# A change to a kernel

A Trainium2 kernel in raw Bass. Each change is traced through the code before it is run; then its result is given, and at the end why.

## The inputs

From the reference program:

~~~python
D_MODEL = 1024
BATCH = 1
SEQ = 512
DEPTH = 2
HEAD_DIM = 64
EPS = 1e-6
NEG_INF = -1e30
A_HEADS = 8
A_BRANCHES = ((128, 1), (512, 4), (2048, 16))
T5_BUCKETS = 32
T5_MAX_DIST = 1024
B_HEADS = 8
B_Q_RANK = 768
B_KV_RANK = 256
B_NOPE = 64
B_ROPE = 32
B_V = 64
ROPE_BASE = 10000.0
ATTN_BLOCK = 128
C_GROUPS = 8
C_GROUP_W = 64
C_CHUNK = 128
C_WIDTH = C_GROUPS * C_GROUP_W
D_HEADS = 8
GRID_W = 64
NA_ROWS = 8
NA_COLS = 16
FFN_HIDDEN = -(-8 * D_MODEL // (3 * 256)) * 256
A_WIDTH = A_HEADS * HEAD_DIM
D_WIDTH = D_HEADS * HEAD_DIM
EVEN_IN = 3 * A_WIDTH + B_Q_RANK + B_KV_RANK + B_ROPE
EVEN_MIX = A_WIDTH + B_HEADS * B_V
ODD_IN = 2 * C_WIDTH + 3 * D_WIDTH
ODD_MIX = C_WIDTH + D_WIDTH
N_EVEN = (DEPTH + 1) // 2
N_ODD = DEPTH // 2
DEPTH_2 = 1
HEAD_SIZE = 64
D_RWKV = D_MODEL
N_HEADS_RWKV = D_RWKV // HEAD_SIZE
DECAY_RANK = 64
AAA_RANK = 64
GATE_RANK = 128
VRES_RANK = 32
D_CONV = D_MODEL
CONV_WIDTH = 31
D_FF = 4 * D_MODEL
RMS_EPS = 1e-6
LN_EPS = 1e-5
DEPTH_3 = 1
def setup_inputs(seed=0):
    out = dict(first_inputs(seed))
    for name, value in second_inputs(seed + 1).items():
        if name != "x":
            out[name + "_2"] = value
    for name, value in third_inputs(seed + 2).items():
        if name != "x":
            out[name + "_3"] = value
    return out
def setup_inputs(seed=0):
    import zlib
    import numpy as np
    out = dict(_drawn_inputs(seed))
    spreads = {}
    factors = {'w_decay_up_2': 5.265,
     'k_k_2': 2.712,
     'gn_gain_2': 4.637,
     'gn_bias_2': 8.0,
     'conv_b_2': 8.0,
     'conv_ln_gain_2': 4.426,
     'conv_ln_bias_2': 8.0,
     'rel_bias_3': 6.65,
     'norm_mix_g_3': 3.576,
     'm_conv_w_3': 3.237,
     'm_conv_b_3': 200.0,
     'm_norm_g_3': 27.861,
     'da_lambda_3': 8.0,
     'da_norm_g_3': 25.915,
     'norm_ffn_g_3': 4.461,
     'ffn_conv_b_3': 4.79,
     'norm_ple_g_3': 200.0,
     'w_ple_gate_3': 28.744,
     'norm_final_g_3': 24.369,
     'p_3': 8.0,
     'w_ple_3': 8.0}
    for name, (base, spread) in spreads.items():
        noise = np.random.default_rng([zlib.crc32(name.encode()), seed]).standard_normal(out[name].shape)
        drawn = base * np.exp(spread * noise) if base else spread * noise
        out[name] = __import__('jax').numpy.asarray(drawn.astype(out[name].dtype))
    for name, factor in factors.items():
        out[name] = (out[name] * factor).astype(out[name].dtype)
    return out
~~~

## The kernel

This version passes the check below. Parts that the changes do not touch are left out, as marked.

~~~python
import math
from contextlib import ExitStack
import numpy as np
import concourse.bass as bass
from concourse import mybir
F32 = mybir.dt.float32
F32R = mybir.dt.float32r
ACT = mybir.ActivationFunctionType
ALU = mybir.AluOpType
AX = mybir.AxisListType.X
P = 128
S = 512
ST = S // P
# ... lines 14 to 28 left out
class Count:
    def __init__(self, nc, ctx, name, step=1, credit=8):
        self.sem = ctx.enter_context(nc.semaphore(name))
        self.step, self.credit = step, credit
        self.base = credit * step
    def done(self, n):
        return (n + 1) * self.step + self.base
    def freed(self, n, depth):
        return (n + 1 - depth) * self.step + self.base
    def advance(self, n):
        self.base += n * self.step
# ... lines 40 to 98 left out
def build(nc, a, out, scratch, stop=None):
    top = ExitStack()
    with top:
        counts = []
        def sem(name, step=1, credit=0):
# ... lines 104 to 139 left out
        scored = sem("scored")
        maxed = sem("maxed", credit=8)
        exped = sem("exped", credit=8)
        weighed = sem("weighed", credit=8)
        pturned = sem("pturned", credit=8)
        pcopied = sem("pcopied", credit=8)
        mixed = sem("mixed", credit=8)
        outdone = sem("outdone", credit=8)
        copied_act, copied_dve = pcopied, weighed
        consts_made = sem("consts_made")
        pool_did = sem("pool_did")
# ... lines 151 to 195 left out
        bank = [top.enter_context(nc.psum_tensor(f"bank{i}", [P, S], F32)) for i in range(8)]
# ... lines 197 to 235 left out
        def tail_on_act(act, n, gain, both=None):
# ... lines 237 to 249 left out
        def tail_on_pool(pool, both=None):
# ... lines 251 to 273 left out
        def project(g, lo, hi=None, src=None, cut_here=(), scalar=None, vector=None, kts=None, group=1, tiles=None, mode="ch", cols=None,
# ... lines 275 to 295 left out
            first = [j < 2 if outer else j % group == 0 for j in range(n)]
# ... lines 297 to 305 left out
            pairs = ((n - 3) // 2 if early else (n - 2) // 2) if looped else 0
# ... lines 307 to 678 left out
        def pair_attention(ops, v_of, out_of, probs, probs_t, factor, biased=None, band=None, staged_first=False, beneath=None, each_pair=None,
                           act_extra=None, dve_extra=None, band_here=None, masked=None):
            PAIRS, B = 4, 4
            N = PAIRS * B
            q_hi, k_hi, q_lo, k_lo = ops["parts"]
            with ExitStack() as ctx:
                negmax, den, recip = sb(ctx, "negmax", [P, 4]), sb(ctx, "den", [P, 2, 2 * B]), sb(ctx, "recip", [P, 2 * B])
                spread = sb(ctx, "spread_factor", [P, S])
                sc_ps, pt_ps, o_ps = bank[0:2] + bank[6:8], bank[2:4], bank[4:6]
                scores_left = maxed if band is not None else exped
                heads = [slice(0, 64), slice(64, 128)]
                with nc.Block() as block:
                    @block.tensor
                    def _(pe):
# ... lines 693 to 718 left out
                        def mix(s):
# ... lines 720 to 722 left out
                            if b == 0 and i >= 2:
                                pe.wait_ge(outdone.sem, outdone.done(i - 2))
# ... lines 725 to 730 left out
                            last.then_inc(mixed.sem, 1)
                        def turn_factor(i):
                            pe.wait_ge(factor_spread.sem, factor_spread.done(i))
                            if i >= 1:
                                pe.wait_ge(outdone.sem, outdone.done(i - 1))
# ... lines 736 to 751 left out
                    def _(dve):
                        def peak(s):
                            i, b = divmod(s, B)
                            for m in range(2):
                                u = 2 * s + m
                                c = u % 4
                                dve.wait_ge(scored.sem, scored.done(u))
                                dve.wait_ge(exped.sem, exped.freed(u, 4))
                                if band_here and b == 0 and m == 0:
                                    band_here(dve, i)
                                if band is not None:
                                    w0 = (3 - b) * P
                                    dve.tensor_tensor_reduce(biased[:, c, :], sc_ps[c][:], band(i, m)[:, w0:w0 + S], -1.0, 3.0e38,
                                                             ALU.add, ALU.min, negmax[:, c:c + 1]).then_inc(maxed.sem, 1)
                                else:
                                    dve.tensor_reduce(negmax[:, c:c + 1], sc_ps[c][:], AX, ALU.max, negate=True).then_inc(maxed.sem, 1)
                        def copy(s):
                            dve.wait_ge(pturned.sem, pturned.done(2 * s + 1))
                            dve.wait_ge(mixed.sem, mixed.freed(s, 2))
                            dve.tensor_copy(probs_t[:, (2 * s + 1) % 4, :], pt_ps[1][:]).then_inc(copied_dve.sem, 1)
                        def spread_factor(i):
                            dve.wait_ge(exped.sem, exped.done(2 * B * i + 2 * B - 1))
# ... lines 774 to 777 left out
                            dve.tensor_copy(spread[:].rearrange("p (u c) -> p u c", c=64), recip[:].unsqueeze(2).broadcast_to([P, 2 * B, 64])).then_inc(factor_spread.sem, 1)
                        def finish(i):
                            dve.wait_ge(mixed.sem, mixed.done(B * i + B - 1))
                            dve.wait_ge(factor_copied.sem, factor_copied.done(i))
                            if band is not None:
                                dve.tensor_tensor(in_tiles(out_of(i)), backward(o_ps[i % 2][:]), backward(factor[:, i % 2, :]), ALU.mult).then_inc(outdone.sem, 1)
                                return
                            dve.tensor_tensor(out_of(i), o_ps[i % 2][:], factor[:, i % 2, :], ALU.mult).then_inc(outdone.sem, 1)
# ... lines 786 to 810 left out
                    def _(act):
                        def expo(s):
                            i, b = divmod(s, B)
                            for m in range(2):
                                u = 2 * s + m
                                c = u % 4
                                act.wait_ge(maxed.sem, maxed.done(u))
                                act.wait_ge(pturned.sem, pturned.freed(u, 4))
                                act.activation(probs[:, c, :], biased[:, c, :] if band is not None else sc_ps[c][:], ACT.Exp, bias=negmax[:, c:c + 1],
                                               scale=1.0 if band is None else -1.0, accum_out=den[:, i % 2, 2 * b + m:2 * b + m + 1]).then_inc(exped.sem, 1)
                        def copy(s):
                            act.wait_ge(pturned.sem, pturned.done(2 * s))
                            act.wait_ge(mixed.sem, mixed.freed(s, 2))
                            act.activation(probs_t[:, 2 * s % 4, :], pt_ps[0][:], ACT.Copy).then_inc(copied_act.sem, 1)
                        def copy_factor(i):
                            act.wait_ge(factor_turned.sem, factor_turned.done(i))
                            if i >= 2:
                                act.wait_ge(outdone.sem, outdone.done(i - 2))
                            act.activation(factor[:, i % 2, :], o_ps[(i + 1) % 2][:], ACT.Copy).then_inc(factor_copied.sem, 1)
# ... lines 830 to 834 left out
                        for s in range(N):
                            i, b = divmod(s, B)
                            copy(s)
                            if b < 2 and i + 1 < PAIRS:
                                if i >= 1 and b == 0:
                                    act.wait_ge(scored.sem, scored.done(2 * B * i - 1))
# ... lines 841 to 857 left out
                for c in (scored, maxed, exped, pturned):
                    c.advance(2 * N)
                for c in (copied_act, copied_dve, mixed):
                    c.advance(N)
                for c in (factor_spread, factor_turned, factor_copied, outdone, staged):
                    c.advance(PAIRS)
                rounded.advance(2 * PAIRS)
        def causal_attention(pairs, v_of, vdim, store, band, ops, at, beneath, last_band, act_extra, dve_extra):
            U, AHEAD = 8, 2
            with ExitStack() as ctx:
                probs, probs_t, biased = at
                q_hi, k_hi, q_lo, k_lo = ops["parts"]
                heads = [slice(0, 64), slice(64, 128)]
# ... lines 871 to 876 stand in the diff
                    for i in range(pairs):
                        body(i, i == pairs - 1)
                def ahead(step, i, u, last):
                    if u + AHEAD < U:
                        step(i, u + AHEAD)
                    elif not last:
                        step(i + 1, u + AHEAD - U)
                with nc.Block() as block:
                    @block.tensor
                    def _(pe):
                        def score(i, b):
                            if b == 0:
                                pe.wait_ge(staged.sem, staged.done(i))
                            own = slice(b * P, (b + 1) * P)
                            pe.wait_ge(maxed.sem, maxed.freed(i * U + 2 * b + 1, 4))
                            for n, (q, k) in enumerate(((q_hi, k_hi), (q_lo, k_hi), (q_hi, k_lo))):
                                for m, hp in enumerate(heads):
                                    last = nc.tensor.matmul(sc_ps[(2 * b + m) % 4][:, 0:keys(2 * b)], q(i)[hp, own], k(i)[hp, 0:keys(2 * b)], start=n == 0, stop=n == 2)
                                    if n == 2:
                                        last.then_inc(scored.sem, 1)
                        def turn(i, u):
                            pe.wait_ge(exped.sem, exped.done(i * U + u))
                            pe.wait_ge(pcopied.sem, pcopied.freed(i * U + u, 2))
                            for t in range(keys(u) // P):
                                last = nc.tensor.transpose(pt_ps[u % 2][:, t * P:(t + 1) * P], probs[:, u % 4, t * P:(t + 1) * P], ident)
# ... lines 902 to 910 stand in the diff
                            for u in range(U):
                                if u % 2 == 0 and u // 2 + 1 < ST:
                                    score(i, u // 2 + 1)
# ... lines 914 to 918 left out
                            mix(i, U - 1)
# ... lines 920 to 922 left out
                    def _(dve):
                        def peak(i, u):
                            b = u % 2
                            dve.wait_ge(scored.sem, scored.done(i * U + u))
                            dve.wait_ge(exped.sem, exped.freed(i * U + u, 2))
                            if i == pairs - 1 and u == 0:
                                last_band(dve)
# ... lines 930 to 950 stand in the diff
                            peak(0, u)
                        over_pairs(dve, pair)
                    @block.scalar
                    def _(act):
                        def expo(i, u):
                            b = u % 2
                            act.wait_ge(maxed.sem, maxed.done(i * U + u))
                            act.wait_ge(pturned.sem, pturned.freed(i * U + u, 4))
                            act.activation(probs[:, u % 4, 0:keys(u)], biased[:, b, 0:keys(u)], ACT.Exp,
                                           bias=negmax[:, b:b + 1], scale=-1.0, accum_out=den[:, u:u + 1]).then_inc(exped.sem, 1)
                        def copy(i, u):
                            act.wait_ge(pturned.sem, pturned.done(i * U + u))
                            act.wait_ge(mixed.sem, mixed.freed(i * U + u, 2))
                            act.activation(probs_t[:, u % 2, 0:keys(u)], pt_ps[u % 2][:, 0:keys(u)], ACT.Copy).then_inc(pcopied.sem, 1)
                        def stage(i, n):
                            if i >= 2 and n == 0:
                                act.wait_ge(scored.sem, scored.done((i - 1) * U - 1))
                            ops["act"](act, i, n)
                        def pair(i, last):
                            for u in range(U):
# ... lines 971 to 977 left out
                        for u in range(AHEAD):
                            expo(0, u)
                        over_pairs(act, pair)
# ... lines 981 to 988 stand in the diff
        def in_four(load_part):
            return lambda sp, slot: [load_part(sp, slot, q) for q in range(4)]
        def ev_words(c, cols=512):
# ... lines 992 to 996 left out
        def ukv_words(half):
            return in_four(lambda sp, slot, q: sp.dma_start(
                slot[:, q * 256:(q + 1) * 256].rearrange("p (h c) -> p h c", h=4),
                a["ev_w_ukv"][q // 2 * P:(q // 2 + 1) * P, q % 2 * 512:(q % 2 + 1) * 512].rearrange("p (h two c) -> p two h c", h=4, two=2)[:, half]))
# ... lines 1001 to 1020 left out
        def two(c0, c1):
# ... lines 1022 to 1026 left out
        mix_slabs = ([("glu", t, two(GLU0 + 256 * t, GLU0 + D + 256 * t)) for t in range(4)] + [("rkv", t, plain(w2, 8, 512 * t, 512)) for t in range(6)]
# ... lines 1028 to 1160 left out
        def cut_beneath(g, tiles, after=None):
# ... lines 1162 to 1191 left out
        def ending(gain):
# ... lines 1193 to 1209 left out
            with ExitStack() as ctx:
                p_t, ple, sg, otok = sb(ctx, "p_t", [P, 2, S]), sb(ctx, "ple", [P, DT, S]), sb(ctx, "sg3", [P, DT, S]), sb(ctx, "otok", [P, ST, D])
                sq_last = work[:, 0, :]
                with nc.Block() as block:
# ... lines 1214 to 1273 left out
                    def _(act):
# ... lines 1275 to 1280 left out
                        act.activation(r_row, bank[6][:], ACT.Sqrt, bias=eps[:, 0:1], scale=1.0 / D).then_inc(en["root"].sem, 1)
# ... lines 1282 to 1301 left out
                        act.activation(r_col[:], bank[7][:, 0:ST], ACT.Sqrt, bias=eps[:, 0:1], scale=1.0 / D).then_inc(en["rcol"].sem, 1)
# ... lines 1303 to 1308 left out
                    def _(dve):
                        def cut_slab(sl):
                            for c in range(HALVES):
                                until(dve, "rounded", HALVES * (sl - 1) + c)
                                dve.tensor_tensor(half(ring_cut, sl, c), half(ring, sl, c), half(ring_hi, sl, c).bitcast(F32), ALU.subtract).then_inc(en["cut"].sem, 1)
                        def finish(n):
                            until(dve, "sig", n)
                            dve.tensor_tensor(sg[:, n, :], sg[:, n, :], ple[:, n, :], ALU.mult)
                            dve.drain()
                            dve.tensor_tensor(x[:, n, :], x[:, n, :], sg[:, n, :], ALU.add).then_inc(en["xdone"].sem, 1)
# ... lines 1319 to 1348 left out
        def heads_to_channels(t, ss, factor, take, first=None, then=None, pe_first=None):
            with nc.Block() as block:
                @block.scalar
                def _(act):
                    act.drain()
                    act.activation(ss[:], ss[:], ACT.Sqrt, bias=eps[:, 0:1], scale=1.0 / P).then_inc(rooted.sem, 1)
# ... lines 1355 to 1363 left out
                def _(dve):
# ... lines 1365 to 1367 left out
                    dve.reciprocal(ss[:], ss[:])
# ... lines 1369 to 1402 left out
        def mlstm(conv, rows, tri, bcol, cum, mv, o_tok, loads, ss, dump):
            MHD = 128
            with ExitStack() as ctx:
                wexp, probs, probs_t = (h_hi_f[:, c:c + 2, :] for c in (0, 2, 4))
                negmax, den, floor = sb(ctx, "m_negmax", [P, 2]), sb(ctx, "m_den", [P, ST]), sb(ctx, "m_floor", [P, ST])
# ... lines 1408 to 1413 stand in the diff
                    for i in range(4):
                        body(i, i == 3)
                def ahead(step, i, u, last, by=AHEAD):
# ... lines 1417 to 1420 left out
                with nc.Block() as block:
                    @block.tensor
                    def _(pe):
                        def score(i, u):
                            pe.wait_ge(weighed.sem, weighed.freed(i * ST + u, 4))
                            nc.tensor.matmul(sc_ps[u][:, 0:keys(u)], conv[i][:, u * P:(u + 1) * P], conv[4 + i][:, 0:keys(u)], start=True, stop=True).then_inc(scored.sem, 1)
                        def turn(i, u):
                            pe.wait_ge(weighed.sem, weighed.done(i * ST + u))
                            pe.wait_ge(pcopied.sem, pcopied.freed(i * ST + u, 2))
                            for t in range(u + 1):
                                last = nc.tensor.transpose(pt_ps[u % 2][:, t * P:(t + 1) * P], probs[:, u % 2, t * P:(t + 1) * P], ident)
# ... lines 1432 to 1440 stand in the diff
                            for u in range(ST):
                                ahead(score, i, u, last)
                                turn(i, u)
# ... lines 1444 to 1452 left out
                    @block.vector
                    def _(dve):
                        def peak(i, u):
# ... lines 1456 to 1464 stand in the diff
                            dve.wait_ge(exped.sem, exped.done(i * ST + u))
                            dve.wait_ge(pturned.sem, pturned.freed(i * ST + u, 2))
                            dve.scalar_tensor_tensor(probs[:, b, 0:keys(u)], sc_ps[u][:, 0:keys(u)], MHD ** -0.5, wexp[:, b, 0:keys(u)], ALU.mult, ALU.mult,
                                                     accum_out=den[:, u:u + 1])
                            dve.drain().then_inc(weighed.sem, 1)
                        def two_factors(c):
                            dve.scalar_tensor_tensor(absden[:, c], den[:, c], -1.0, den[:, c], ALU.mult, ALU.max)
                            dve.drain()
                            dve.tensor_tensor(absden[:, c], absden[:, c], floor[:, c], ALU.max)
# ... lines 1474 to 1493 stand in the diff
                        dve.drain()
                        for u in range(AHEAD):
                            peak(0, u)
                        weigh(0, 0)
                        over_heads(dve, head)
                    @block.scalar
                    def _(act):
                        def expo(i, u):
# ... lines 1502 to 1508 stand in the diff
                            act.wait_ge(mixed.sem, mixed.freed(i * ST + u, 2))
# ... lines 1510 to 1529 stand in the diff
                        pool.wait_ge(mp["rows"].sem, mp["rows"].done(0))
                        for i in range(4):
                            if i == 3:
                                pool.wait_ge(mp["last_rows"].sem, mp["last_rows"].done(0))
                            for u in range(ST):
                                own = rows[i][u][:, u * P:(u + 1) * P]
                                pool.tensor_tensor(own, own, tri[:], ALU.add).then_inc(pool_did.sem, 1)
# ... lines 1537 to 1544 stand in the diff
                @block.vector
                def _(dve):
                    dve.tensor_copy(x[:, k, :], src)
        def rwkv(rkv, a_t, ld, gate):
# ... lines 1549 to 1555 left out
            with ExitStack() as ctx:
# ... lines 1557 to 1578 left out
                heads = [slice(0, 64), slice(64, 128)]
                halves = [slice(0, SLAB // 2), slice(SLAB // 2, SLAB)]
                PP, UU, VV, Y, N = bank[0:2], bank[2:4], bank[4:6], bank[6], bank[7]
                def tok(t):
                    return slice(t * LCH, (t + 1) * LCH)
# ... lines 1584 to 1587 left out
                def v_of(t):
                    return rkv[:, 2 * DT:3 * DT, tok(t)]
# ... lines 1590 to 1614 left out
                with nc.Block() as block:
# ... lines 1616 to 1936 left out
                    def _(pool):
# ... lines 1938 to 1952 left out
                        def finish(t):
                            until(pool, "out", t)
                            pool.tensor_tensor(fin, fin, per_head("gn_bias"), ALU.add)
                            pool.drain()
                            pool.tensor_tensor(fin, fin, bon[t % 3], ALU.add)
                            pool.drain()
                            pool.tensor_tensor(r_of(t), fin, gate[:, :, tok(t)], ALU.mult)
                            pool.drain().then_inc(rk["fin"].sem, 1)
# ... lines 1961 to 2052 left out
        def mixing_front(z, gl, rkv, lo, keep, r_final, ld, a_t):
# ... lines 2054 to 2069 left out
            first = [next(q for q, v in enumerate(tiles) if v[0] == sl) for sl in range(NS + 1)]
# ... lines 2071 to 2255 left out
                    dve.scalar_tensor_tensor(sum_both, sum_x, EPS, sum_fx, ALU.mult, ALU.add).then_inc(mx["both"].sem, 1)
# ... lines 2257 to 2618 left out
        with ExitStack() as lay1:
# ... lines 2620 to 2623 left out
            o_tok = sb(lay1, "o_tok1", [P, ST, S])
# ... lines 2625 to 2698 left out
                            last.then_inc(mg["mixed"].sem, 1)
# ... lines 2700 to 2836 left out
        MH, MD = 4, 128
        with ExitStack() as lay3:
            (hm, hm_cut), (hd_t, hd_cut) = sb_both(lay3, "hm", [P, MH, S]), sb_both(lay3, "hd", [P, MH, S])
            r_keep = sb(lay3, "r_keep", [P, S])
            with ExitStack() as mid:
                dq, dk, dv = (sb(mid, n_, [P, 4, S]) for n_ in ("dq", "dk", "dv"))
                lv, prod, lam = sb(mid, "lv", [64, 4]), sb(mid, "prod", [64, 2]), sb(mid, "lam", [P, 2])
                ss, dump = sb(mid, "head_sums", [P, ST * 4]), sb(mid, "square_dump", [P, P])
                with ExitStack() as ctx:
                    mv, mo = sb(ctx, "mv", [P, ST, S]), sb(ctx, "mo", [P, 4, S])
                    b_if, tri = sb(ctx, "b_if", [MH, 2]), sb(ctx, "tri", [P, P])
                    bcol = sb(ctx, "bcol", [P, ST, MH])
# ... lines 2849 to 2853 left out
                    o_tok = qk[:, 0:ST, 0:S]
# ... lines 2855 to 2868 left out
                    def small_loads(sp):
                        sp.dma_start(b_if[:], a["b_if_t"]).then_inc(loaded.sem, 16)
                        sp.dma_start(tri[:], a["c_causal_band"][:, 3 * P:4 * P]).then_inc(loaded.sem, 16)
                        sp.wait_ge(pool_did.sem, pool_did.done(0))
# ... lines 2873 to 2882 left out
                    def prepare_on_act(act, j):
# ... lines 2884 to 2886 left out
                        if j == 1:
                            until(act, "took", 0)
                            act.activation(pre_i, pre_i, ACT.Identity, bias=b_if[:, 0:1]).then_inc(mp["pre"].sem, 1)
# ... lines 2890 to 2895 left out
                            act.activation(tmp4, tmp4, ACT.Ln, bias=ones[0:MH, 0:1]).then_inc(mp["log"].sem, 1)
# ... lines 2897 to 2913 left out
                    def cut_gates(dve):
                        until(dve, "hi", 0)
                        dve.tensor_tensor(wg_cut[:], wg[:], wg_hi[:].bitcast(F32), ALU.subtract).then_inc(mp["lo"].sem, 1)
# ... lines 2917 to 2953 left out
                    def store_rows(sp, j):
                        if j == 1:
                            small_loads(sp)
                        if j == 4:
                            until(sp, "e4", 0)
                            for u in range(ST):
                                sp.dma_start(bass.AP(tensor=rows_m.tensor, offset=start[u], ap=[[ROW, MH], [1, wide[u]]]), e4[:, u, 0:wide[u]]).then_inc(mp["stored"].sem, 16)
                    def rows_back(sp):
                        until(sp, "stored", ST - 1)
                        sp.dma_start(pool_words[:, first_slot * SLAB:first_slot * SLAB + 3 * ROW],
                                     bass.AP(tensor=rows_m.tensor, offset=0, ap=[[0, P], [1, 3 * ROW]])).then_inc(mp["rows"].sem, 16)
# ... lines 2965 to 2970 left out
                    def last_loads(sp):
                        sp.dma_start(row_home[3], bass.AP(tensor=rows_m.tensor, offset=3 * ROW, ap=[[0, P], [1, ROW]])).then_inc(mp["last_rows"].sem, 16)
# ... lines 2973 to 2979 left out
                    for name, n in dict(hi=1, lo=1, made=1, took=1, pre=1, log=1, e4=1, stored=ST, conv=8, rows=1, last_rows=1).items():
# ... lines 2981 to 2985 left out
                    def make_lambda(eng):
# ... lines 2987 to 2989 left out
                        elif eng is nc.scalar:
                            eng.wait_ge(summed.sem, summed.done(0))
                            eng.activation(lam[:], bank[4][:, 0:2], ACT.Exp).then_inc(squared.sem, 1)
                        else:
                            eng.wait_ge(squared.sem, squared.done(0))
                            eng.tensor_tensor(lam[:, 0:1], lam[:, 1:2], lam[:, 0:1], ALU.subtract)
                            eng.drain()
                            eng.tensor_scalar(lam[:, 0:1], lam[:, 0:1], -LAM_INIT, None, ALU.add)
                    heads_to_channels(o_tok, ss, 1.0, lambda dve, k, ps: dve.scalar_tensor_tensor(hm[:, k, :], ps[:], vec("m_norm", k), mo[:, k, :],
# ... lines 2999 to 3002 left out
                with ExitStack() as ctx:
                    gate_slot = g_gates3["s0"]
                    o_tok = sb(ctx, "o_tok3", [P, ST, S])
                    turned_probs = sb(ctx, "turned_probs", [P, 4, S])
                    eighths = [slice(n * SLAB // 8, (n + 1) * SLAB // 8) for n in range(8)]
                    first = sb(ctx, "first_map", [P, P])
                    r2 = sb(ctx, "r2", [P, 1])
# ... lines 3010 to 3015 left out
                    def head_squares(act, i, u):
                        n = i * 8 + u
                        if n == 31:
                            act.drain()
# ... lines 3020 to 3026 stand in the diff
                        if 3 <= u < 7 and k < DT:
                            act.activation(h_hi[:, k, :], x[:, k, :], ACT.Copy, scale=gain3(k)).then_inc(tail_hi.sem, 1)
                        elif 3 <= u < 7:
# ... lines 3030 to 3033 left out
                    def gate_operands(dve, i, u):
# ... lines 3035 to 3037 left out
                        elif 4 <= u < 8:
                            part = eighths[k - DT]
                            dve.wait_ge(early_hi.sem, early_hi.done(k - DT))
                            last = dve.tensor_tensor(ring_cut[:, gate_slot, part], ring[:, gate_slot, part], ring_hi[:, gate_slot, part].bitcast(F32), ALU.subtract)
# ... lines 3042 to 3044 left out
                        nc.tensor.matmul(bank[4][:], ones, s_one[:], start=True, stop=True).then_inc(summed.sem, 1)
                    def root_final(eng):
# ... lines 3047 to 3058 stand in the diff
                    mp["band"].advance(1)
                    heads_to_channels(o_tok, ss, 1.0 - LAM_INIT, lambda dve, k, ps: dve.tensor_scalar(in_tiles(hd_t[:, k, :]), backward(ps[:]), vec("da_norm", k), None, ALU.mult),
# ... lines 3061 to 3072 left out
            def final_x(dve, j):
                if j == 2:
                    dve.reciprocal(s_one[:], s_one[:])
# ... lines 3076 to 3176 left out
~~~

## The check

Each version is built for the chip and then run in the instruction-level simulator with its race detector on. The run must end, and the outputs must be finite and agree with the reference within bounds. A version can fail by a data race, a semaphore race, a deadlock, NaN or inf, wrong values, a read of memory that it has not written, or a refusal by the build. The simulator fills memory that was never written with NaN and refuses most reads of bytes that still belong to an earlier tile. The race detector takes semaphore waits and drains, with what follows from them, as order. Queue order serves between TensorE's matmuls and transposes, except in the row-tile case below; on another engine it does not order a compute instruction's write after an earlier compute instruction's read, whatever the distance. It also counts as data races, when nothing orders them, two engines on one PSUM bank and 32-partition quadrant, reads included; two matmuls from different row tiles of one tiling mode into one bank and quadrant; and two Pool instructions in which different Q7 cores both read or both write the same 16 partitions, the cores being counted from each operand's start partition. A wait on an engine's compute instruction covers its earlier compute instructions. Most reads of SBUF or PSUM bytes last written under another tensor's name are refused, padding included.

## Change 1, to the kernel above

~~~diff
--- before.py
+++ after.py
@@ -871,6 +871,8 @@
                 negmax, den, recip = sb(ctx, "negmax", [P, 2]), sb(ctx, "den", [P, U]), sb(ctx, "recip", [P, U])
                 sc_ps, pt_ps, o_ps = bank[0:2] + bank[6:8], bank[2:4], bank[4:6]
                 parts = ops["n"]
+                def result(u):
+                    return o_ps[u // 2 % 2][:, u % 2 * vdim:(u % 2 + 1) * vdim]
                 def keys(u):
                     return (u // 2 + 1) * P
                 def over_pairs(eng, body):
@@ -902,9 +904,10 @@
                             last.then_inc(pturned.sem, 1)
                         def mix(i, u):
                             pe.wait_ge(pcopied.sem, pcopied.done(i * U + u))
-                            pe.wait_ge(outdone.sem, outdone.freed(i * U + u, 2))
+                            if u % 2 == 0:
+                                pe.wait_ge(outdone.sem, outdone.freed((i * U + u) // 2, 2))
                             for t in range(keys(u) // P):
-                                last = nc.tensor.matmul(o_ps[u % 2][:, 0:vdim], probs_t[:, u % 2, t * P:(t + 1) * P], v_of(i, u, t),
+                                last = nc.tensor.matmul(result(u), probs_t[:, u % 2, t * P:(t + 1) * P], v_of(i, u, t),
                                                         start=t == 0, stop=t == keys(u) // P - 1)
                             last.then_inc(mixed.sem, 1)
                         def pair(i, last):
@@ -930,21 +933,24 @@
                             w0 = (3 - u // 2) * P
                             dve.tensor_tensor_reduce(biased[:, b, 0:keys(u)], sc_ps[u % 4][:, 0:keys(u)], band(i)[:, w0:w0 + keys(u)], -1.0, 3.0e38,
                                                      ALU.add, ALU.min, negmax[:, b:b + 1]).then_inc(maxed.sem, 1)
-                        def finish(i, u):
-                            dve.wait_ge(mixed.sem, mixed.done(i * U + u))
-                            dve.reciprocal(recip[:, u:u + 1], den[:, u:u + 1])
+                        def finish(i, b):
+                            two = slice(2 * b, 2 * b + 2)
+                            dve.wait_ge(mixed.sem, mixed.done(i * U + 2 * b + 1))
+                            dve.reciprocal(recip[:, two], den[:, two])
                             dve.drain()
-                            store(dve, i, u, o_ps[u % 2], recip[:, u:u + 1]).then_inc(outdone.sem, 1)
+                            store(dve, i, b, result(2 * b), result(2 * b + 1), recip[:, two]).then_inc(outdone.sem, 1)
                         def pair(i, last):
                             for u in range(U):
                                 ahead(peak, i, u, last)
                                 if 2 <= u < 2 + parts and not last:
                                     ops["dve"](dve, i + 1, u - 2)
                                 dve_extra(dve, i, u)
-                                if u >= 2:
-                                    finish(i, u - 2)
-                            finish(i, U - 2)
-                            finish(i, U - 1)
+                                if u == 1 and i > 0:
+                                    finish(i - 1, U // 2 - 1)
+                                if u >= 3 and u % 2:
+                                    finish(i, (u - 3) // 2)
+                            if last:
+                                finish(i, U // 2 - 1)
                         for n in range(parts):
                             ops["dve"](dve, 0, n)
                         for u in range(AHEAD):
@@ -981,8 +987,9 @@
                     @block.sync
                     def _(sp):
                         beneath(sp)
-                for c in (scored, maxed, exped, pturned, pcopied, mixed, outdone):
+                for c in (scored, maxed, exped, pturned, pcopied, mixed):
                     c.advance(U * pairs)
+                outdone.advance(U // 2 * pairs)
                 staged.advance(pairs)
                 rounded.advance(pairs * parts)
         w_ev, w_od, w2, w3 = a["ev_w_in"], a["od_w_in"], a["w_in_2"], a["w_in_3"]
@@ -1408,6 +1415,8 @@
                 absden = sb(ctx, "m_absden", [P, ST])
                 sc_ps, pt_ps, o_ps = bank[0:2] + bank[6:8], bank[2:4], bank[4:6]
                 AHEAD = 2
+                def result(u):
+                    return o_ps[u // 2][:, u % 2 * MHD:(u % 2 + 1) * MHD]
                 def keys(u):
                     return (u + 1) * P
                 def over_heads(eng, body):
@@ -1432,9 +1441,10 @@
                             last.then_inc(pturned.sem, 1)
                         def mix(i, u):
                             pe.wait_ge(pcopied.sem, pcopied.done(i * ST + u))
-                            pe.wait_ge(outdone.sem, outdone.freed(i * ST + u, 2))
+                            if u % 2 == 0:
+                                pe.wait_ge(outdone.sem, outdone.freed((i * ST + u) // 2, 2))
                             for t in range(u + 1):
-                                last = nc.tensor.matmul(o_ps[u % 2][:, 0:MHD], probs_t[:, u % 2, t * P:(t + 1) * P], mv[:, t, bass.ds(i * MHD, MHD)],
+                                last = nc.tensor.matmul(result(u), probs_t[:, u % 2, t * P:(t + 1) * P], mv[:, t, bass.ds(i * MHD, MHD)],
                                                         start=t == 0, stop=t == u)
                             last.then_inc(mixed.sem, 1)
                         def head(i, last):
@@ -1456,9 +1466,7 @@
                             b = u % 2
                             dve.wait_ge(exped.sem, exped.freed(i * ST + u, 2))
                             dve.wait_ge(pool_did.sem, pool_did.done(i * ST + u))
-                            dve.tensor_reduce(negmax[:, b:b + 1], rows[i][u], AX, ALU.max, negate=True)
-                            dve.drain()
-                            dve.tensor_tensor(floor[:, u:u + 1], negmax[:, b:b + 1], bcol[:, u, bass.ds(i, 1)], ALU.add).then_inc(maxed.sem, 1)
+                            dve.tensor_reduce(negmax[:, b:b + 1], rows[i][u], AX, ALU.max, negate=True).then_inc(maxed.sem, 1)
                         def weigh(i, u):
                             b = u % 2
                             dve.wait_ge(scored.sem, scored.done(i * ST + u))
@@ -1474,20 +1482,23 @@
                             dve.drain()
                             dve.reciprocal(absden[:, c], absden[:, c])
                             dve.drain()
-                        def finish(i, u):
-                            c = slice(u, u + 1)
-                            dve.wait_ge(mixed.sem, mixed.done(i * ST + u))
-                            dve.tensor_scalar(o_tok[:, u, bass.ds(i * MHD, MHD)], o_ps[u % 2][:, 0:MHD], absden[:, c], None, ALU.mult).then_inc(outdone.sem, 1)
+                        def finish(i, b):
+                            dve.wait_ge(mixed.sem, mixed.done(i * ST + 2 * b + 1))
+                            for u in (2 * b, 2 * b + 1):
+                                last = dve.tensor_scalar(o_tok[:, u, bass.ds(i * MHD, MHD)], result(u), absden[:, u:u + 1], None, ALU.mult)
+                            last.then_inc(outdone.sem, 1)
                         def head(i, last):
                             for u in range(ST):
-                                if u >= 2:
-                                    finish(i, u - 2)
                                 ahead(peak, i, u, last)
                                 ahead(weigh, i, u, last, by=1)
+                                if u == 1 and i > 0:
+                                    finish(i - 1, 1)
+                                if u == 3:
+                                    finish(i, 0)
                                 if u % 2 == 0:
                                     two_factors(slice(u, u + 2))
-                            finish(i, ST - 2)
-                            finish(i, ST - 1)
+                            if last:
+                                finish(i, 1)
                         dve.wait_ge(mp["bcol_t"].sem, mp["bcol_t"].done(0))
                         dve.tensor_scalar(bcol[:], bank[5][:, 0:ST * MH].rearrange("p (t h) -> p t h", t=ST), -1.0, None, ALU.mult)
                         dve.wait_ge(mp["rows"].sem, mp["rows"].done(0))
@@ -1502,7 +1513,7 @@
                             b = u % 2
                             act.wait_ge(maxed.sem, maxed.done(i * ST + u))
                             act.wait_ge(weighed.sem, weighed.freed(i * ST + u, 2))
-                            act.activation(floor[:, u:u + 1], floor[:, u:u + 1], ACT.Exp)
+                            act.activation(floor[:, u:u + 1], negmax[:, b:b + 1], ACT.Exp, bias=bcol[:, u, bass.ds(i, 1)])
                             act.activation(wexp[:, b, 0:keys(u)], rows[i][u], ACT.Exp, bias=negmax[:, b:b + 1]).then_inc(exped.sem, 1)
                         def copy(i, u):
                             act.wait_ge(pturned.sem, pturned.done(i * ST + u))
@@ -1510,20 +1521,20 @@
                             act.activation(probs_t[:, u % 2, 0:keys(u)], pt_ps[u % 2][:, 0:keys(u)], ACT.Copy).then_inc(pcopied.sem, 1)
                         def square(n):
                             i, u = n // ST, n % ST
-                            act.wait_ge(outdone.sem, outdone.done(n))
+                            act.wait_ge(outdone.sem, outdone.done(n // 2))
                             square_sum(act, o_tok[:, u, i * MHD:(i + 1) * MHD], ss[:, u * 4 + i:u * 4 + i + 1], dump)
                         def head(i, last):
                             for u in range(ST):
                                 copy(i, u)
                                 ahead(expo, i, u, last)
-                                if i * ST + u >= 3:
-                                    square(i * ST + u - 3)
+                                if i * ST + u >= 4:
+                                    square(i * ST + u - 4)
                         for u in range(AHEAD):
                             expo(0, u)
                         over_heads(act, head)
                         act.drain()
                         act.activation(dump[:, 0:1], eps[:, 0:1], ACT.Sqrt)
-                        for n in range(4 * ST - 3, 4 * ST):
+                        for n in range(4 * ST - 4, 4 * ST):
                             square(n)
                     @block.gpsimd
                     def _(pool):
@@ -1537,8 +1548,9 @@
                     @block.sync
                     def _(sp):
                         loads(sp)
-                for c in (scored, maxed, exped, weighed, pturned, pcopied, mixed, outdone, pool_did):
+                for c in (scored, maxed, exped, weighed, pturned, pcopied, mixed, pool_did):
                     c.advance(4 * ST)
+                outdone.advance(2 * ST)
                 mp["bcol_t"].advance(1)
         def copy_x(src, k):
             with nc.Block() as block:
@@ -3020,7 +3032,7 @@
                             act.activation(dump[:, 0:1], eps[:, 0:1], ACT.Sqrt)
                         for m in (n - 4,) if n < 31 else (27, 29, 31):
                             if m >= 0 and m % 2:
-                                act.wait_ge(outdone.sem, outdone.done(m))
+                                act.wait_ge(outdone.sem, outdone.done(m // 2))
                                 c, t = m // 8, m % 8 // 2
                                 square_sum(act, o_tok[:, t, c * P:(c + 1) * P], ss[:, t * 4 + c:t * 4 + c + 1], dump[:])
                         k = i * 4 + u - 3
@@ -3047,12 +3059,11 @@
                         if eng is nc.scalar:
                             eng.wait_ge(summed.sem, summed.done(0))
                             eng.activation(s_one[:], bank[4][:], ACT.Sqrt, bias=eps[:, 0:1], scale=1.0 / D)
-                    def subtract(dve, i, u, ps, r):
-                        if u % 2 == 0:
-                            return dve.tensor_scalar(first[:], ps[:, 0:P], r, None, ALU.mult)
-                        dve.tensor_tensor(r2[:], r, lam[:, 0:1], ALU.mult)
+                    def subtract(dve, i, b, ps, ps2, r):
+                        dve.tensor_scalar(first[:], ps, r[:, 0:1], None, ALU.mult)
+                        dve.tensor_tensor(r2[:], r[:, 1:2], lam[:, 0:1], ALU.mult)
                         dve.drain()
-                        return dve.scalar_tensor_tensor(o_tok[:, u // 2, bass.ds(i * P, P)], ps[:, 0:P], r2[:], first[:], ALU.mult, ALU.add)
+                        return dve.scalar_tensor_tensor(o_tok[:, b, bass.ds(i * P, P)], ps2, r2[:], first[:], ALU.mult, ALU.add)
                     causal_attention(4, lambda i, u, t: dv[:, t, bass.ds(i * P, P)], P, subtract, band=lambda i: band_3[:, i, :], ops=ops_3,
                                      at=(work, turned_probs[:, 0:2, :], turned_probs[:, 2:4, :]), beneath=load_last_band, last_band=last_band_here,
                                      act_extra=head_squares, dve_extra=gate_operands)
~~~

### Trace

1. Inventory of the hunks.
- `causal_attention`: `result(u)` puts each pair of units side by side in bank 4 or 5.
- `mix` waits on `outdone` only for even u, in units of two.
- `finish(i, b)` covers two units, and the last one slips into the next pair at u == 1. `outdone` advances by 4 per pair.
- `mlstm`: the same `result`, `mix` and `finish` scheme. `outdone` advances by 8.
- `peak` loses the `floor` add and a drain. `expo` computes `floor` from `negmax` with `bcol` as bias.
- `square` lags 4 instead of 3 and waits on `done(n // 2)`.
- `head_squares` waits on `m // 2`.
- `subtract` takes both halves and a two-column `r`.

2. Shapes. In `causal_attention` with vdim 128, `result(0)` is `o_ps[0][:, 0:128]` and `result(1)` is columns 128:256. u=2,3 use `o_ps[1]`, and u=4,5 return to `o_ps[0]`. In `mlstm`, u//2 is 0 or 1. Everything stays within 512 fp32 columns, one bank.

3. Does the second group's `start=True` destroy the first? By the Trainium skill's "PSUM — Partial Sum Buffer", it clears written bits over the bank, not data. The group of unit 2b has issued its `stop` before unit 2b+1 starts, both from the serial `mix`. No group is left open, so the columns keep their sums.

4. Can DVE read a bank while PE writes it? `finish` waits for `mixed.done(i * U + 2 * b + 1)`, the second unit. The next write to that bank is mix of unit 2b+4, index n=(i*U+u)//2, waiting for `outdone.freed(n, 2)`, i.e. result n-2. Sample: i=1, u=0 gives n=4 and needs outdone index 2, finish(0,2), the last reader of bank 4. i=1, u=2 needs index 3, finish(0,3), for bank 5. The odd unit follows its even partner on PE. No conflict here.

5. `outdone` counts. Each causal pair makes finishes at u=3,5,7 and one at the next u==1, or at the end when `last`: 4 each, 16 in all, matching `U // 2 * pairs`. mlstm has finish(i,0) at u=3 and finish(i,1) at the next u==1 or the end: 8 increments, matching `2 * ST`. First trip: `freed(0,2)` is base-1, met by the credit.

6. Deadlock in causal? finish(i-1,3) now follows peak(i,3). That peak needs score(i,1), issued by PE at pair i, u=0, before turn(i,0), and exped of (i,1), issued by ACT ahead in the prior pair. The mixed value it needs is (i-1,7), from `mix(i, U - 1)` at the end of the previous pair. PE first needs finish(i-1,3) at mix(i,2), after score(i,1). finish(i,0) follows peak(i,5), which needs score(i,2) at PE u=2 and exped of (i,3), issued at ACT u=1; PE needs finish(i,0) only at mix(i,4). No cycle.

7. Do ACT's squares close a loop? At n=i*8+u with m=n-4 odd, u=5 needs finish(i,0), DVE trip 3; u=1 needs finish(i-1,2), DVE trip 7 of the previous pair; u=3 needs finish(i-1,3), DVE trip 1. The peaks before those need exponentials ACT issued at least one trip earlier. At n=31, m=31 needs index 15, the final finish, as the old wait also needed the final result. The ACT body order lies in left-out lines 971-977, but this dependence on copy(3,7) is not new.

8. `den` and `recip` in causal. finish(i-1,3) reads `den[:, 6:8]` at pair i, u=1. expo(i,6) rewrites column 6 only after maxed of peak(i,6), issued by DVE at u=4; a wait on that covers the earlier reciprocal. Columns 0:2 are read at u=3, and expo(i+1,0) needs peak(i+1,0) at u=6. `recip` is rewritten a whole pair later, across drains.

9. `subtract`: `first[:]` is rewritten while the previous `scalar_tensor_tensor` may still read it? The `dve.drain()` after the reciprocal stands between, and the same drain covers `r2` and makes `recip` visible. The drain after `r2` orders both `first` and `r2` before use. The arithmetic remains ps·r0 + ps2·r1·lam[0], stored at `o_tok[:, b, ...]` with b equal to the old u//2.

10. mlstm `peak`: the removed drain served `negmax` to `floor` on DVE; DVE no longer reads `negmax`. The increment sits on the reduce itself. The next `negmax` slot write waits for exped two units back, and that increment is on `wexp`, after the `floor` activation, so both ACT readers are covered.

11. New ACT operand `bcol[:, u, bass.ds(i, 1)]`: [P,1] fp32 in SBUF, legal as a bias. Who orders its write? DVE writes `bcol`, then `dve.drain()`, then peak(0,0), whose maxed ACT waits for. The result is exp(negmax+bcol), as before. `floor` needs no earlier initialisation, since it is now only an output there.

12. `floor` against DVE. two_factors(0:2) at u=0 reads it after weigh(i,1) has waited exped. expo(i+1,0) overwrites column 0 after peak(i+1,0), DVE u=2. Columns 2:4 are read at u=2 and rewritten after peak(i+1,2), next head u=0. Ordered both ways.

13. `absden` with late finishes. finish(i,0) at u=3 reads columns 0:2, and the next writer is head i+1, u=0, behind weigh(i+1,1) and its drain. finish(i-1,1) at u=1 reads 2:4; the writer at u=2 comes after weigh(i,3)'s drain. Each read gets its own head's factors, and two_factors ends in a drain.

14. mlstm deadlock. finish(i-1,1) follows weigh(i,2), which needs expo(i,2) (ACT u=0), score(i,2) (PE u=0) and turn(i,0). ACT's square at u=2 needs it after expo(i+1,0), whose peak comes at DVE u=2, after that finish; the finish itself needs mixed(i-1,3), which does not depend on it. finish(i,0) follows weigh(i+1,0), needing expo(i+1,0) at ACT u=2 and turn(i,2); copies there need mixed(i,0) only. square of finish(i,0) comes at the next head's u=0. Lines 1444-1452, with PE's mix placement, are left out; mix one trip behind turn or right after it both run.

15. Squares cover n=0..11 in the loop and 12..15 after, each once, waiting indices 0..7. Bank 5's early `bcol` read precedes mix(0,2) through weighed, pturned and pcopied.

16. Weighing: no fault is met in printed lines. The riskiest access is DVE's delayed read of banks 4 and 5 against PE's refill, closed by `outdone.freed((i * U + u) // 2, 2)`; next is `floor`, closed by the maxed wait. Remaining doubt lies in left-out loaders or callers that might count `outdone`. The version is forecast to pass.

Verdict before the run: it passes the check (chance of passing: 88 in 100).

### Result

The version passed the check. It also gave the right result on a Trainium2 chip.

## Why change 1 passed

A near version failed with a data race:

~~~text
PsumBankConflict: PSUM bank conflict (core 0): PE WRITE(bank5) and the earlier DVE READ(bank5) both use PSUM bank 5, partitions 0-31, and nothing orders them: the earlier instruction is DVE instruction #1795 and engine PE is only synchronized with DVE instructions through #1791.
[cut]
~~~

From that version to this one (the hunks that bear on the fault; 8 others are left out):

~~~diff
--- before.py
+++ after.py
@@ -873,5 +873,5 @@
                 parts = ops["n"]
                 def result(u):
-                    return o_ps[u % 2][:, u // 2 % 2 * vdim:(u // 2 % 2 + 1) * vdim]
+                    return o_ps[u // 2 % 2][:, u % 2 * vdim:(u % 2 + 1) * vdim]
                 def keys(u):
                     return (u // 2 + 1) * P
@@ -905,5 +905,6 @@
                         def mix(i, u):
                             pe.wait_ge(pcopied.sem, pcopied.done(i * U + u))
-                            pe.wait_ge(outdone.sem, outdone.freed(i * U + u, 4))
+                            if u % 2 == 0:
+                                pe.wait_ge(outdone.sem, outdone.freed((i * U + u) // 2, 2))
                             for t in range(keys(u) // P):
                                 last = nc.tensor.matmul(result(u), probs_t[:, u % 2, t * P:(t + 1) * P], v_of(i, u, t),
@@ -933,9 +934,10 @@
                             dve.tensor_tensor_reduce(biased[:, b, 0:keys(u)], sc_ps[u % 4][:, 0:keys(u)], band(i)[:, w0:w0 + keys(u)], -1.0, 3.0e38,
                                                      ALU.add, ALU.min, negmax[:, b:b + 1]).then_inc(maxed.sem, 1)
-                        def finish(i, u):
-                            dve.wait_ge(mixed.sem, mixed.done(i * U + u))
-                            dve.reciprocal(recip[:, u:u + 1], den[:, u:u + 1])
+                        def finish(i, b):
+                            two = slice(2 * b, 2 * b + 2)
+                            dve.wait_ge(mixed.sem, mixed.done(i * U + 2 * b + 1))
+                            dve.reciprocal(recip[:, two], den[:, two])
                             dve.drain()
-                            store(dve, i, u, result(u), recip[:, u:u + 1]).then_inc(outdone.sem, 1)
+                            store(dve, i, b, result(2 * b), result(2 * b + 1), recip[:, two]).then_inc(outdone.sem, 1)
                         def pair(i, last):
                             for u in range(U):
@@ -1412,5 +1417,5 @@
                 AHEAD = 2
                 def result(u):
-                    return o_ps[u % 2][:, u // 2 * MHD:(u // 2 + 1) * MHD]
+                    return o_ps[u // 2][:, u % 2 * MHD:(u % 2 + 1) * MHD]
                 def keys(u):
                     return (u + 1) * P
@@ -1437,5 +1442,6 @@
                         def mix(i, u):
                             pe.wait_ge(pcopied.sem, pcopied.done(i * ST + u))
-                            pe.wait_ge(outdone.sem, outdone.freed(i * ST + u, 4))
+                            if u % 2 == 0:
+                                pe.wait_ge(outdone.sem, outdone.freed((i * ST + u) // 2, 2))
                             for t in range(u + 1):
                                 last = nc.tensor.matmul(result(u), probs_t[:, u % 2, t * P:(t + 1) * P], mv[:, t, bass.ds(i * MHD, MHD)],
@@ -1477,18 +1483,21 @@
                             dve.reciprocal(absden[:, c], absden[:, c])
                             dve.drain()
-                        def finish(i, u):
-                            c = slice(u, u + 1)
-                            dve.wait_ge(mixed.sem, mixed.done(i * ST + u))
-                            dve.tensor_scalar(o_tok[:, u, bass.ds(i * MHD, MHD)], result(u), absden[:, c], None, ALU.mult).then_inc(outdone.sem, 1)
+                        def finish(i, b):
+                            dve.wait_ge(mixed.sem, mixed.done(i * ST + 2 * b + 1))
+                            for u in (2 * b, 2 * b + 1):
+                                last = dve.tensor_scalar(o_tok[:, u, bass.ds(i * MHD, MHD)], result(u), absden[:, u:u + 1], None, ALU.mult)
+                            last.then_inc(outdone.sem, 1)
                         def head(i, last):
                             for u in range(ST):
-                                if u >= 2:
-                                    finish(i, u - 2)
                                 ahead(peak, i, u, last)
                                 ahead(weigh, i, u, last, by=1)
+                                if u == 1 and i > 0:
+                                    finish(i - 1, 1)
+                                if u == 3:
+                                    finish(i, 0)
                                 if u % 2 == 0:
                                     two_factors(slice(u, u + 2))
-                            finish(i, ST - 2)
-                            finish(i, ST - 1)
+                            if last:
+                                finish(i, 1)
                         dve.wait_ge(mp["bcol_t"].sem, mp["bcol_t"].done(0))
                         dve.tensor_scalar(bcol[:], bank[5][:, 0:ST * MH].rearrange("p (t h) -> p t h", t=ST), -1.0, None, ALU.mult)
~~~

The easiest break was PE refilling a result bank while DVE still reads it. Here `result(u)` puts both units of a finish in one bank: causal units 2b and 2b+1 share `o_ps[u // 2 % 2]`, and mLSTM uses `o_ps[u // 2]`. `finish` waits for the second unit's `mixed`. An even `mix` waits for `outdone.freed((i * U + u) // 2, 2)`, the finish two results back, which is the last reader of that bank. The odd unit follows on PE.

The near version chose the bank by `u % 2` and waited for `outdone.freed(i * U + u, 4)`. Unit n could then write while unit n-2's result, in the same bank at other columns, was still being read, because only unit n-4 was covered. Its message says this: a PE write to bank5 against the earlier DVE read #1795, with PE synchronized only through #1791. The mLSTM had the same pattern with `ST`, and the message does not say which loop raised it; the pair is likely unit n against n-2.

The deciding rule is the check's: two engines on one bank and quadrant need order, reads included, so disjoint columns do not help. "PSUM — Partial Sum Buffer" reports the same as a hardware collision on trn2. The new version also ran correctly on a chip.

The trace in hindsight. The forecast was right. Step 4 decided it: for i=1, u=0 the index is n=4, and `freed` with depth 2 needs index 2, which is finish(0,2), the last reader of bank 4. For u=2 it needs index 3, for bank 5. Recounted, both hold. 

The deadlock checks of steps 6, 7 and 14 rested partly on left-out loop bodies (PE's and ACT's order in the causal loop, PE's `mix` placement in mLSTM). The pass settles that these orders do not hang. It also settles step 16's doubt about left-out users of `outdone`.

To carry over. When PSUM results are packed several to a bank, check that the wait before a write covers the last reader of the whole bank, not just of the columns being rewritten.
